# A change to a kernel

A Trainium2 kernel in raw Bass. Each change is traced through the code before it is run; then its result is given, and at the end why.

## The inputs

From the reference program:

~~~python
D_MODEL = 1024
BATCH = 1
SEQ = 2048
DEPTH = 1
N_MIXERS = 4
BLOCK = 128
EPS = 1e-6
SB_HEADS = 16
SB_HEAD_DIM = D_MODEL // SB_HEADS
SB_WIDTH = SB_HEADS * SB_HEAD_DIM
GM_WIDTH = 2 * D_MODEL
GM_CHUNK = 128
GM_GROUPS = 16
CV_WIDTH = 2 * D_MODEL
CV_KERNEL = 31
FX_HEADS = 16
FX_HEAD_DIM = D_MODEL // FX_HEADS
FX_WIDTH = FX_HEADS * FX_HEAD_DIM
kernel_name = "hybrid_sb_gmlp_conv_fox_trunk"
_drawn_inputs = setup_inputs
def setup_inputs(seed: int = 0) -> dict:
    key = jax.random.key(seed)
    ks = iter(jax.random.split(key, 32))
    nA, nB, nC, nD = _layer_counts()
    f32 = jnp.float32
    def nrm(shape, scale):
        return jax.random.normal(next(ks), shape, f32) * scale
    def gain(n, width):
        return 1.0 + nrm((n, width), 0.02)
    d_in = D_MODEL ** -0.5
    return {
        "x": nrm((BATCH, SEQ, D_MODEL), 1.0),
        "a_norm": gain(nA, D_MODEL),
        "a_w_in": nrm((nA, D_MODEL, 4 * SB_WIDTH), d_in),
        "a_w_out": nrm((nA, SB_WIDTH, D_MODEL), SB_WIDTH ** -0.5),
        "b_norm": gain(nB, D_MODEL),
        "b_w_in": nrm((nB, D_MODEL, 3 * GM_WIDTH), d_in),
        "b_v_ln_g": gain(nB, GM_WIDTH),
        "b_v_ln_b": nrm((nB, GM_WIDTH), 0.02),
        "b_w_s": nrm((nB, GM_GROUPS, GM_CHUNK, GM_CHUNK), GM_CHUNK ** -0.5),
        "b_b_s": 1.0 + nrm((nB, GM_GROUPS, GM_CHUNK), 0.1),
        "b_w_out": nrm((nB, GM_WIDTH, D_MODEL), GM_WIDTH ** -0.5),
        "c_norm": gain(nC, D_MODEL),
        "c_w_in": nrm((nC, D_MODEL, 3 * CV_WIDTH), d_in),
        "c_conv_w": nrm((nC, CV_KERNEL, CV_WIDTH), CV_KERNEL ** -0.5),
        "c_conv_b": nrm((nC, CV_WIDTH), 0.02),
        "c_ln_g": gain(nC, CV_WIDTH),
        "c_ln_b": nrm((nC, CV_WIDTH), 0.02),
        "c_w_out": nrm((nC, CV_WIDTH, D_MODEL), CV_WIDTH ** -0.5),
        "d_norm": gain(nD, D_MODEL),
        "d_w_in": nrm((nD, D_MODEL, 4 * FX_WIDTH + FX_HEADS), d_in),
        "d_b_f": 3.0 + nrm((nD, FX_HEADS), 0.5),
        "d_w_out": nrm((nD, FX_WIDTH, D_MODEL), FX_WIDTH ** -0.5),
        "final_norm": 1.0 + nrm((D_MODEL,), 0.02),
    }
def setup_inputs(seed=0):
    import zlib
    import numpy as np
    out = dict(_drawn_inputs(seed))
    spreads = {}
    factors = {'a_norm': 4.658, 'final_norm': 2.825}
    for name, (base, spread) in spreads.items():
        noise = np.random.default_rng([zlib.crc32(name.encode()), seed]).standard_normal(out[name].shape)
        drawn = base * np.exp(spread * noise) if base else spread * noise
        out[name] = __import__('jax').numpy.asarray(drawn.astype(out[name].dtype))
    for name, factor in factors.items():
        out[name] = (out[name] * factor).astype(out[name].dtype)
    return out
~~~

## The kernel

This version passes the check below. Parts that the changes do not touch are left out, as marked.

~~~python
import concourse.bass as bass
from concourse import mybir
from contextlib import ExitStack
F32 = mybir.dt.float32
F32R = mybir.dt.float32r
BF16 = mybir.dt.bfloat16
ALU = mybir.AluOpType
ACT = mybir.ActivationFunctionType
P = 128
S = 2048
D = 1024
H = 16
DH = D // H
KT = D // P
NB = S // P
CH = 512
NC = S // CH
CB = CH // P
EPS = 1e-6
Z_SCALE = DH ** -0.5
HD = D // 2
HH = H // 2
GB = 2
GT = GB * P
SCRATCH = 1024
KB = 1024
AT_IDENT = SCRATCH + 128
AT_HT_HI = AT_IDENT + 512
AT_HT_LO = AT_HT_HI + 64 * KB
BASE = AT_HT_LO + 64 * KB
AT_W = [(BASE + 8 * KB * b, BASE + 8 * KB * b + 4 * KB) for b in range(2)]
# ... lines 32 to 35 left out
AT_DV = BASE + 68 * KB
AT_OST = BASE + 80 * KB
AT_A = BASE + 84 * KB
AT_B = BASE + 86 * KB
AT_MASK = BASE + 88 * KB
AT_VT = BASE + 90 * KB
AT_SMALL = AT_VT + 512
AT_WV = [(BASE, BASE + 16 * KB), (BASE + 32 * KB, BASE + 48 * KB)]
# ... lines 44 to 59 stand in the diff
AT_GT0 = BASE + 32 * KB
AT_M_HI1 = BASE + 40 * KB
AT_M_LO1 = BASE + 48 * KB
AT_XAGAIN = BASE + 56 * KB
AT_NORM_ROW = BASE + 64 * KB
AT_JUNK2 = BASE + 68 * KB
AT_STAT2 = BASE + 70 * KB
def place(nc, name, shape, dt, offset):
    return nc.alloc_sbuf_tensor_at(name, shape, dt, offset=offset)
def as_f32(ap):
    return ap.bitcast(F32)
# ... lines 71 to 88 stand in the diff
NT = len(TILES)
NG = len(GROUPS)
GROUP_OF = {(TILES[t][0], TILES[t][1], c): g for g, (t, c) in enumerate(GROUPS)}
FIRST_G = [min(g for g, (t, _) in enumerate(GROUPS) if t == n) for n in range(NT)]
FINAL_G = [max(g for g, (t, _) in enumerate(GROUPS) if t == n) for n in range(NT)]
# ... lines 94 to 99 left out
STEPS = [(h, c, j, r) for h in range(H) for c in range(NC) for j in range(c, NC) for r in range(CB)]
HS = len(STEPS) // H
NS = len(STEPS)
LEAD_SCORES = 9
LEAD_TURN = 2
LEAD_SCAN = 6
# ... lines 106 to 112 stand in the diff
def done_step(g):
    n = -LEAD_SCORES - 1
    while filled(n) < (g + 1) * QPM:
        n += 1
# ... lines 117 to 126 stand in the diff
def sigma_block(m):
    _, c, j, r = STEPS[m]
    return CB - 1 - r if j == c else r
def turn_width(m):
    _, c, j, _ = STEPS[m]
    return (sigma_block(m) + 1) * P if j == c else CH
def chunk_end(m):
    h, c, j, r = STEPS[m]
# ... lines 135 to 150 stand in the diff
        nonlocal count
        ins.then_inc(chain, 1)
        count = count + 1
        dve.wait_ge(chain, count)
    link(nc.vector.reciprocal(recip, root))
    link(nc.vector.tensor_tensor(tmp, recip, recip, ALU.mult))
    link(nc.vector.tensor_tensor(tmp, tmp, mean_sq, ALU.mult))
# ... lines 158 to 164 stand in the diff
            return ctx.enter_context(nc.semaphore(name))
        def sems(name, count):
            return [sem(f"{name}{n}") for n in range(count)]
        ident = place(nc, "ident", [P, P], F32, AT_IDENT)
        hT_hi = place(nc, "hT_hi", [P, NC, KT, CH], F32R, AT_HT_HI)
        hT_lo = place(nc, "hT_lo", [P, NC, KT, CH], F32R, AT_HT_LO)
        wv_hi = [place(nc, f"wv_hi{f}", [P, KT, HD], F32R, AT_WV[f][0]) for f in range(2)]
        wv_lo = [place(nc, f"wv_lo{f}", [P, KT, HD], F32R, AT_WV[f][1]) for f in range(2)]
        wv_raw = [place(nc, f"wv_raw{f}", [P, KT, HD], F32, AT_WV[f][1]) for f in range(2)]
# ... lines 174 to 187 stand in the diff
        w_raw = [place(nc, f"w_raw{b}", [P, KT, P], F32, AT_W[b][1]) for b in range(2)]
        made_hi = place(nc, "made_hi", [P, CH], F32R, AT_A)
        made_lo = place(nc, "made_lo", [P, CH], F32R, AT_B)
        k_parts = place(nc, "k_parts", [P, S], F32R, AT_Y)
        q_parts = [place(nc, f"q_parts{n}", [P, CH], F32R, AT_X + 4 * KB * n) for n in range(2)]
        q_swapped = [place(nc, f"q_swapped{n}", [P, CH], F32R, AT_X + 4 * KB * n + 2 * KB) for n in range(2)]
        dv_head = place(nc, "dv_head", [P, NB, P], F32R, AT_DV)
# ... lines 195 to 200 left out
        og_hi = place(nc, "first_o_hi", [P, KT, GT], F32, AT_OG_HI)
        og_lo = place(nc, "first_o_lo", [P, KT, GT], F32, AT_OG_LO)
        gate = place(nc, "first_gate", [P, KT, GT], F32, AT_GATE)
# ... lines 204 to 206 left out
        t_ps = [pb(f"turn_ps{n}") for n in range(RT)]
        o_ps = pb("o_ps")
        p_ps = [pb(f"proj_ps{n}") for n in range(RP)]
        row_ps = z_ps + t_ps[:2]
        s_ident = sem("ident_ready")
# ... lines 212 to 217 stand in the diff
        s_sumsq = sem("sum_squares_ready")
        s_mean = sem("mean_square_ready")
# ... lines 220 to 226 stand in the diff
        s_v = sem("v_ready")
# ... lines 228 to 239 stand in the diff
        s_wraw = sems("w_raw_loaded", 2)
        s_whi = sem("w_hi_ready")
        s_wlo = sem("w_lo_ready")
        s_p = sem("projected")
        s_phi = sem("made_hi_ready")
# ... lines 245 to 251 stand in the diff
        s_r = sem("scan_ready")
# ... lines 253 to 255 left out
        s_dvused = sem("dv_chunk_used")
        s_o = sem("o_ready")
        s_ost = sem("o_evacuated")
# ... lines 259 to 274 stand in the diff
                def load_x(s):
# ... lines 276 to 278 left out
                def load_xT(s):
                    if s >= 3:
                        sp.wait_ge(s_hlo, s - 2)
# ... lines 282 to 303 stand in the diff
                    sp.dma_start(w_raw[t % 2][:], w_qkg[column_tile_index(TILES[t])]).then_inc(s_wraw[t % 2], 16)
                def load_k(h, j):
                    sp.wait_ge(s_gst, stores_through(GROUP_OF["k", h // 2, j]))
                    if h:
                        sp.wait_ge(s_z, STEPS.index((h - 1, j, j, CB - 1)) + 1)
                    rows, cols = slice(D + h * DH, D + (h + 1) * DH), slice(j * CH, (j + 1) * CH)
                    sp.dma_start(as_f32(k_parts[0:DH, cols]), qk_hi[rows, cols]).then_inc(s_k[j], 16)
                    sp.dma_start(as_f32(k_parts[DH:P, cols]), qk_lo[rows, cols]).then_inc(s_k[j], 16)
                def load_q(h, c):
                    sp.wait_ge(s_gst, stores_through(GROUP_OF["q", h // 2, c]))
                    before = (h, c - 2) if c >= 2 else (h - 1, c + 2)
                    if before[0] >= 0:
                        sp.wait_ge(s_z, STEPS.index((*before, NC - 1, CB - 1)) + 1)
                    rows, cols = slice(h * DH, (h + 1) * DH), slice(c * CH, (c + 1) * CH)
# ... lines 318 to 330 stand in the diff
                load_wv(0, 0)
# ... lines 332 to 341 left out
                for s in range(4, NB):
                    load_xT(s)
                    if s + 1 < NB:
                        load_x(s + 1)
# ... lines 346 to 383 stand in the diff
                        load_q(0, 1)
                    h, at = (n + HS // 2) // HS, (n + HS // 2) % HS - HS // 2
                    if h < H:
                        if h and at == -20:
                            load_k(h, 0)
                        if h and at == -19:
                            load_k(h, 1)
                        if h and at == -17:
# ... lines 392 to 408 stand in the diff
                            load_q(h, 3)
                    if WO_FROM <= n < WO_FROM + KT:
                        k = n - WO_FROM
# ... lines 412 to 464 stand in the diff
                    pe.wait_ge(s_chain, CHAIN * (s + 1))
                    if s >= len(row_ps):
                        pe.wait_ge(s_scaled, s - len(row_ps) + 1)
                    nc.tensor.transpose(row_ps[s % len(row_ps)][:, 0:P], scale[:, s:s + 1].to_broadcast([P, P]),
# ... lines 469 to 499 left out
                def project(start, stop):
                    for i in range(start, stop):
                        g, n = i // QPM, i % QPM
                        t, c = GROUPS[g]
                        if n == 0:
                            if g == FIRST_G[t]:
                                pe.wait_ge(s_wlo, t + 1)
                            if g < RP:
                                pe.wait_ge(s_vst, 2 * NB - RP + g + 1)
                            else:
                                pe.wait_ge(s_plo, g - RP + 1)
                        k, (a, b) = n // 3, ((w_hi, hT_hi), (w_hi, hT_lo), (w_lo, hT_hi))[n % 3]
                        last = nc.tensor.matmul(p_ps[g % RP][:], a[t % 2][:, k, :], b[:, c, k, :],
                                                start=(n == 0), stop=(n == QPM - 1))
                        if n == QPM - 1:
                            last.then_inc(s_p, 1)
# ... lines 516 to 529 left out
                def turn(m):
# ... lines 531 to 534 left out
                    for t in range(turn_width(m) // P):
                        lo = t * P if j == c else 0
                        last = nc.tensor.transpose(t_ps[m % RT][:, t * P:(t + 1) * P],
                                                   u_t[unit][t][:, r * P - lo:(r + 1) * P - lo], ident[:])
                    last.then_inc(s_t, 1)
                def weigh(m):
# ... lines 541 to 547 stand in the diff
                    pe.wait_ge(s_lo, m + 1)
                    weights = dv_head[:, j * CB + sigma_block(m), :]
                    nc.tensor.matmul(o_ps[:, 0:w], weights, rt_hi[m % RT][:, 0:w], start=begin, stop=False)
                    last = nc.tensor.matmul(o_ps[:, 0:w], weights, rt_lo[m % RT][:, 0:w], start=False, stop=end)
                    if end:
# ... lines 553 to 564 stand in the diff
                    if inside(n + LEAD_TURN):
                        if n + LEAD_TURN == RT - 1:
                            pe.wait_ge(s_vT, 1)
# ... lines 568 to 572 left out
            def _(act):
# ... lines 574 to 581 left out
                def h_hi(s):
                    c, tok = block_of(s)
                    act.wait_ge(s_scaled, s + 1)
# ... lines 585 to 591 stand in the diff
                    if v >= 2:
# ... lines 593 to 605 stand in the diff
                    act.wait_ge(s_p, g + 1)
                    if g:
                        act.wait_ge(s_gst, stores_through(g - 1))
                    if kind == "g":
                        nc.scalar.activation(as_f32(made_hi[:]), p_ps[g % RP][:], ACT.Sigmoid).then_inc(s_phi, 1)
# ... lines 611 to 632 left out
                def empty(e):
                    act.wait_ge(s_o, e + 1)
                    if e >= RO:
                        act.wait_ge(s_oout[e % RO], 32 * (e // RO))
                    nc.scalar.activation(o_st[e % RO][:], o_ps[:], ACT.Copy).then_inc(s_ost, 1)
                def store_o(e):
                    h, c = e // NC, e % NC
                    rows, cols = slice(h * DH, (h + 1) * DH), slice(c * CH, (c + 1) * CH)
# ... lines 641 to 650 stand in the diff
                h_hi(1)
# ... lines 652 to 654 left out
                root(2)
# ... lines 656 to 691 stand in the diff
                    ended = chunk_end(n - 1) if inside(n - 1) else None
                    if ended is not None:
                        empty(ended)
                    if inside(n + LEAD_SCORES):
                        stick(n + LEAD_SCORES)
# ... lines 697 to 702 left out
                    for g in GROUPS_DONE[n]:
# ... lines 704 to 709 stand in the diff
                        nc.scalar.activation(wo_hi[:, k, :], wo_raw[:, k, :], ACT.Copy).then_inc(s_wohi, 1)
            @block.vector
            def _(dve):
                def mean(s):
                    dve.wait_ge(s_sumsq, s + 1)
                    nc.vector.tensor_scalar(stat[:, s, 1:2], stat[:, s, 0:1], 1.0 / D, EPS, ALU.mult, ALU.add).then_inc(s_mean, 1)
                def chain(s):
# ... lines 717 to 723 stand in the diff
                def h_lo(s):
                    c, tok = block_of(s)
                    dve.wait_ge(s_hhi, s + 1)
                    nc.vector.tensor_tensor(hT_lo[:, c, :, tok], xt[s % 3][:], as_f32(hT_hi[:, c, :, tok]),
# ... lines 728 to 742 stand in the diff
                def made_low(g):
                    kind = TILES[GROUPS[g][0]][0]
                    dve.wait_ge(s_phi, g + 1)
                    if kind == "g":
                        nc.vector.tensor_tensor(as_f32(made_lo[:]), p_ps[g % RP][:], as_f32(made_hi[:]), ALU.mult).then_inc(s_plo, 1)
                    else:
                        nc.vector.tensor_tensor(made_lo[:], p_ps[g % RP][:], as_f32(made_hi[:]), ALU.subtract).then_inc(s_plo, 1)
                def scan(m):
# ... lines 751 to 753 left out
                    if j != c:
# ... lines 755 to 757 left out
                        dve.wait_ge(s_r, m - CB + 1)
                    dve.wait_ge(s_u, m + 1)
                    nc.vector.tensor_tensor_scan(u, u, other, start, ALU.mult, op).then_inc(s_r, 1)
                def lo(m):
                    w = turn_width(m)
# ... lines 763 to 768 stand in the diff
# ... lines 769 to 783 left out
                for s in range(2, NB):
# ... lines 785 to 788 left out
                    if s + 3 < NB:
# ... lines 790 to 808 stand in the diff
                    for g in GROUPS_DONE.get(n - 2, []):
                        made_low(g)
                    if inside(n + LEAD_SCAN):
                        scan(n + LEAD_SCAN)
                    if inside(n):
# ... lines 814 to 819 stand in the diff
                        nc.vector.tensor_tensor(wo_lo[:, k, :], wo_raw[:, k, :], as_f32(wo_hi[:, k, :]), ALU.subtract).then_inc(s_wolo, 1)
def output(nc, x, final_norm, o_hi, o_lo, g_dram, out, wo_hi, wo_lo, vT, s_oout, s_gst, first_hi, first_lo, gate1, s_gate1):
    with ExitStack() as ctx:
        def sem(name):
            return ctx.enter_context(nc.semaphore(name))
# ... lines 825 to 831 left out
        xt = place(nc, "x_again", [P, GB, D], F32, AT_XAGAIN)
# ... lines 833 to 835 left out
        yp = [[[ctx.enter_context(nc.psum_tensor(f"y_ps{p}{b}{f}", [P, CH], F32)) for f in range(2)]
               for b in range(GB)] for p in range(2)]
        s_norm = sem("final_norm_loaded")
# ... lines 839 to 841 left out
        s_gated = sem("gated")
# ... lines 843 to 866 left out
        with nc.Block() as block:
# ... lines 868 to 987 left out
            def _(act):
# ... lines 989 to 1021 left out
                for f in range(2):
                    cols = slice(f * CH, (f + 1) * CH)
                    act.wait_ge(s_out, n + 1 + f)
                    act.dma_start(out[n * P:(n + 1) * P, cols], xt[:, b, cols]).then_inc(s_stored[b] if f == 0 else s_last, 16)
# ... lines 1026 to 1036 stand in the diff
        def sem(name):
            return ctx.enter_context(nc.semaphore(name))
        vT = place(nc, "v_first_T", [P, KT, NB], F32, AT_VT)
        wo_hi = place(nc, "wo_hi", [P, KT, D], F32R, AT_WO_HI)
        wo_lo = place(nc, "wo_lo", [P, KT, D], F32R, AT_WO_LO)
        first_hi = place(nc, "gated_hi0", [P, KT, GT], F32R, AT_FIRST_HI)
        first_lo = place(nc, "gated_lo0", [P, KT, GT], F32R, AT_FIRST_LO)
        gate1 = place(nc, "gate1", [P, KT, GT], F32, AT_GATE1)
# ... lines 1045 to 1051 stand in the diff
    import numpy as np
# ... lines 1053 to 1055 left out
    w_v = w_in[:, 2 * D:3 * D].reshape(KT, P, D // CH, CH).transpose(2, 1, 0, 3)
    w_qkg = np.concatenate([w_in[:, :2 * D], w_in[:, 3 * D:]], axis=1).reshape(KT, P, 3 * KT, P).transpose(2, 1, 0, 3)
# ... lines 1058 to 1073 left out
~~~

## The check

Each version is built for the chip and then run in the instruction-level simulator with its race detector on. The run must end, and the outputs must be finite and agree with the reference within bounds. A version can fail by a data race, a semaphore race, a deadlock, NaN or inf, wrong values, a read of memory that it has not written, or a refusal by the build. The simulator fills memory that was never written with NaN and refuses most reads of bytes that still belong to an earlier tile.

## Change 1, to the kernel above

~~~diff
--- before.py
+++ after.py
@@ -44,16 +44,16 @@
 AT_XT = [BASE + 64 * KB, BASE + 68 * KB, BASE + 72 * KB]
 AT_XROW = [BASE + 76 * KB, BASE + 84 * KB]
 AT_VST = AT_OST
-AT_UNIT = [BASE + 16 * KB, BASE + 24 * KB, BASE + 64 * KB, BASE + 72 * KB]
-AT_JUNK = BASE + 91 * KB
+AT_JUNK = BASE + 92 * KB
 AT_VFIRST = AT_U + 16 * KB
+AT_PAIR = BASE + 76 * KB
 AT_WO_HI = AT_HT_HI
 AT_WO_LO = AT_HT_LO
-AT_FIRST_HI = AT_HT_HI + 32 * KB
-AT_FIRST_LO = AT_HT_HI + 40 * KB
-AT_OG_HI = AT_HT_HI + 48 * KB
-AT_OG_LO = AT_HT_HI + 56 * KB
+AT_OG_HI = AT_HT_HI + 32 * KB
+AT_OG_LO = AT_HT_HI + 40 * KB
 AT_GATE = AT_HT_LO + 32 * KB
+AT_FIRST_HI = AT_OG_LO
+AT_FIRST_LO = AT_GATE
 AT_GATE1 = AT_HT_LO + 40 * KB
 AT_OA = BASE
 AT_OB = BASE + 16 * KB
@@ -71,18 +71,21 @@
 QPM = 3 * KT
 LAST_G = KT - 2
 def column_tiles():
-    tiles = [("k", 0), ("q", 0), ("k", 1), ("q", 1), ("g", 0)]
-    for i in range(2, KT):
-        tiles += [("k", i), ("q", i), ("g", i - 1)]
-    return tiles + [("g", KT - 1)]
+    tiles = []
+    for i in range(KT):
+        tiles += [("k", i), ("q", i)]
+        if i >= 2:
+            tiles.append(("g", i - 2))
+    return tiles + [("g", i) for i in range(LAST_G, KT)]
 def projection_groups():
     number = {tile: n for n, tile in enumerate(TILES)}
     order = []
     for i in range(KT):
         k, q = number["k", i], number["q", i]
-        order += [(k, 0), (q, 0), (k, 1), (k, 2), (k, 3), (q, 1), (q, 2), (q, 3)]
-        if 0 < i < KT - 1:
-            order += [(number["g", i - 1], c) for c in range(NC)]
+        order += [(k, 0), (q, 0), (k, 1)] if i == 0 else [(k, 0), (k, 1), (q, 0)]
+        order += [(k, 2), (k, 3), (q, 1), (q, 2), (q, 3)]
+        if i >= 2:
+            order += [(number["g", i - 2], c) for c in range(NC)]
     return order + [(number["g", i], c) for c in range(NC) for i in (LAST_G, KT - 1)]
 TILES = column_tiles()
 GROUPS = projection_groups()
@@ -106,7 +109,7 @@
 RU, RZ, RT, RO, RP = 3, 2, 3, 2, 2
 BEFORE = 4
 LEAD_FILL = 6
-FILL_NUM, FILL_DEN = 18, 5
+FILL_NUM, FILL_DEN = 171, 50
 def filled(n):
     made = BEFORE * QPM + LEAD_FILL * min(n + 1 + LEAD_SCORES, LEAD_SCORES)
     return min(made + max(n + 1, 0) * FILL_NUM // FILL_DEN, NG * QPM)
@@ -117,10 +120,18 @@
     return n
 DONE = [done_step(g) for g in range(NG)]
 LOAD_W = {DONE[FINAL_G[t - 2]] + 1: t for t in range(2, NT)}
-HI_W = {n + 2: t for n, t in LOAD_W.items()}
-LO_W = {n + 4: t for n, t in LOAD_W.items()}
+HI_W = {n + 5: t for n, t in LOAD_W.items()}
+LO_W = {n + 7: t for n, t in LOAD_W.items()}
 GROUPS_DONE = {n: [g for g in range(BEFORE, NG) if DONE[g] == n] for n in range(-LEAD_SCORES, NS + 8)}
 WO_FROM = DONE[GROUP_OF["g", KT - 1, 1]] + 1
+def each_head(offsets):
+    return {max(HS * h + at, -LEAD_SCORES): (h, j) for h in range(H) for j, at in enumerate(offsets) if h or j > 1}
+PAIR_LOAD = each_head((-17, -14, -10, -3))
+PAIR_DIF = each_head((-14, -11, -7, 0))
+PAIR_HI = each_head((-12, -9, -5, 2))
+PAIR_LO = each_head((-10, -7, -3, 4))
+FIRST_FROM = max(DONE[GROUP_OF["g", KT - 1, 2]] + 1, NS - HS + 4 * CB + 3)
+FIRST_PARTS = 4
 def score_cols(m):
     _, c, j, r = STEPS[m]
     return r * P if j == c else 0
@@ -135,16 +146,6 @@
     return NC * h + c if j == NC - 1 and r == CB - 1 else None
 def inside(m):
     return 0 <= m < NS
-def unit_steps():
-    steps = []
-    for s in range(NB, 2 * NB + 3):
-        units = [(0, s - NB)] if s < 2 * NB else []
-        steps.append(units + ([(1, s - NB - 3)] if s >= NB + 3 else []))
-    return steps
-UNIT_STEPS = unit_steps()
-UNITS = [u for units in UNIT_STEPS for u in units]
-RV = 4
-UNIT_NUMBER = {u: e for e, u in enumerate(UNITS)}
 CHAIN = 5
 def rms_chain(nc, dve, chain, count, mean_sq, root, recip, tmp):
     def link(ins):
@@ -158,7 +159,7 @@
     link(nc.vector.tensor_scalar(tmp, tmp, -0.5, 1.5, ALU.mult, ALU.add))
     link(nc.vector.tensor_tensor(recip, recip, tmp, ALU.mult))
     return count
-def values_and_attention(nc, x, xT, a_norm, w_v, w_qkg, w_out, v_dram, qk_hi, qk_lo, g_dram, dv_dram, o_hi, o_lo,
+def values_and_attention(nc, x, xT, a_norm, w_v, w_qkg, w_out, v_dram, qk_hi, qk_lo, g_dram, o_hi, o_lo,
                          wo_hi, wo_lo, vT, s_oout, s_gst, first_hi, first_lo, gate1, s_gate1):
     with ExitStack() as ctx:
         def sem(name):
@@ -174,14 +175,13 @@
         xt = [place(nc, f"x_T{n}", [P, KT, P], F32, at) for n, at in enumerate(AT_XT)]
         xrow = [place(nc, f"x_rows{n}", [P, D], F32, at) for n, at in enumerate(AT_XROW)]
         vst = [place(nc, f"v_stage{n}", [P, HD], F32, AT_VST + 2 * KB * n) for n in range(2)]
-        va = [place(nc, f"v_here{n}", [P, HD], F32, at) for n, at in enumerate(AT_UNIT)]
-        vb = [place(nc, f"v_next{n}", [P, HD], F32, at + 2 * KB) for n, at in enumerate(AT_UNIT)]
-        dvp = [place(nc, f"dv_parts{n}", [P, HH, 2, DH], F32R, at + 4 * KB) for n, at in enumerate(AT_UNIT)]
+        va = [place(nc, f"v_here{n}", [P, CB, DH], F32, AT_PAIR + 2 * KB * n) for n in range(2)]
+        vb = [place(nc, f"v_next{n}", [P, CB, DH], F32, AT_PAIR + 2 * KB * n + KB) for n in range(2)]
         junk = place(nc, "square_junk", [P, D], BF16, AT_JUNK)
         norm_col = place(nc, "a_norm_col", [P, KT], F32, AT_SMALL)
         stat = place(nc, "stat", [P, NB, 4], F32, AT_SMALL + 32)
         scale = place(nc, "token_scale", [P, NB], F32, AT_SMALL + 32 + 256)
-        zeros = place(nc, "zeros", [DH // 2, D // (DH // 2)], F32, AT_SMALL + 352)
+        zeros = place(nc, "zeros", [H, DH], F32, AT_SMALL + 352)
         v_first = place(nc, "v_first_rows", [NB, D], F32, AT_VFIRST)
         w_hi = [place(nc, f"w_hi{b}", [P, KT, P], F32R, AT_W[b][0]) for b in range(2)]
         w_lo = [place(nc, f"w_lo{b}", [P, KT, P], F32R, AT_W[b][1]) for b in range(2)]
@@ -212,6 +212,7 @@
         s_norm = sem("norm_col_loaded")
         s_x = sems("x_loaded", 2)
         s_xT = sems("xT_loaded", 3)
+        s_wnormed = sem("w_raw_times_norm")
         s_wvraw = [sems(f"wv{f}_raw_loaded", 4) for f in range(2)]
         s_wvhi = sem("wv_hi_ready")
         s_wvlo = sem("wv_lo_ready")
@@ -220,7 +221,6 @@
         s_root = sem("root_ready")
         s_chain = sem("rms_chain")
         s_row = sem("scale_turned")
-        s_normed = sem("xT_times_norm")
         s_scaled = sem("xT_scaled")
         s_hhi = sem("hT_hi_ready")
         s_hlo = sem("hT_lo_ready")
@@ -228,12 +228,11 @@
         s_vst = sem("v_evacuated")
         s_vout = sems("v_stored", 2)
         s_zero = sem("zero_row_ready")
-        s_zout = sem("zero_row_stored")
-        s_va = sems("v_pair_loaded", RV)
+        s_zrow = sem("zero_row_stored")
+        s_va = sems("v_pair_loaded", 2)
         s_dif = sem("dv_ready")
         s_dhi = sem("dv_hi_ready")
         s_dlo = sem("dv_lo_ready")
-        s_dvout = sems("dv_stored", RV)
         s_vfirst = sem("v_first_loaded")
         s_vturned = sem("v_first_turned")
         s_vT = sem("v_first_ready")
@@ -245,7 +244,6 @@
         s_plo = sem("made_lo_ready")
         s_k = sems("k_chunk_loaded", NC)
         s_q = sems("q_chunk_loaded", 2)
-        s_dv = sems("dv_chunk_loaded", NC)
         s_const = sem("constants_ready")
         s_z = sem("scores_ready")
         s_u = sem("u_ready")
@@ -259,16 +257,24 @@
         s_woraw = sems("w_out_raw_loaded", KT)
         s_wohi = sem("w_out_hi_ready")
         s_wolo = sem("w_out_lo_ready")
-        s_group = sems("first_group_part_loaded", 2)
-        s_gated = sem("first_group_steps")
+        s_group = sem("first_group_loaded")
+        s_gsum = sem("first_group_summed")
+        s_gstart = sem("first_group_started")
+        s_gated = sem("first_group_gated")
+        s_ghi = sem("first_group_hi_ready")
         def block_of(s):
             return s // CB, slice((s % CB) * P, (s % CB + 1) * P)
+        def first_ks(part):
+            return range(part * KT // FIRST_PARTS, (part + 1) * KT // FIRST_PARTS)
         def quarter(q):
             return slice(2 * q, 2 * q + 2)
         def v_stored(eng, v):
-            eng.wait_ge(s_vout[v % 2], 16 * (v // 2 + 1))
-        def unit_stored(eng, e):
-            eng.wait_ge(s_dvout[e % RV], 16 * (e // RV + 1))
+            eng.wait_ge(s_vout[v % 2], sum(32 if n % NB else 16 for n in range(v % 2, v + 1, 2)))
+        def dv_free(eng, h, j):
+            if h and j < NC - 1:
+                eng.wait_ge(s_dvused, (NC - 1) * (h - 1) + j + 1)
+            if h and j == NC - 1:
+                eng.wait_ge(s_o, NC * h)
         with nc.Block() as block:
             @block.sync
             def _(sp):
@@ -282,22 +288,13 @@
                     sp.dma_start(xt[s % 3][:], xT[s]).then_inc(s_xT[s % 3], 16)
                 def load_wv(f, q):
                     sp.dma_start(wv_raw[f][:, quarter(q), :], w_v[f, :, quarter(q), :]).then_inc(s_wvraw[f][q], 16)
-                def load_unit(e):
-                    f, t = UNITS[e]
-                    v = NB * f + t
-                    cols = slice(f * HD, (f + 1) * HD)
-                    v_stored(sp, v)
-                    if t < NB - 1:
-                        v_stored(sp, v + 1)
-                    if e >= RV:
-                        unit_stored(sp, e - RV)
-                    sp.dma_start(va[e % RV][:], v_dram[t * P:(t + 1) * P, cols]).then_inc(s_va[e % RV], 16)
-                    sp.dma_start(vb[e % RV][:], v_dram[t * P + 1:(t + 1) * P + 1, cols]).then_inc(s_va[e % RV], 16)
-                def store_unit(e):
-                    f, t = UNITS[e]
-                    sp.wait_ge(s_dlo, e + 1)
-                    sp.dma_start(dv_dram[f * HH:(f + 1) * HH, :, t, :].rearrange("h p n -> p h n"),
-                                 as_f32(dvp[e % RV][:]).rearrange("p h a n -> p h (a n)")).then_inc(s_dvout[e % RV], 16)
+                def load_pair(h, j):
+                    d = NC * h + j
+                    if d >= 2:
+                        sp.wait_ge(s_dlo, d - 1)
+                    blocks = slice(j * CB, (j + 1) * CB)
+                    sp.dma_start(va[d % 2][:], v_dram[h, 0:P, blocks, :]).then_inc(s_va[d % 2], 16)
+                    sp.dma_start(vb[d % 2][:], v_dram[h, 1:P + 1, blocks, :]).then_inc(s_va[d % 2], 16)
                 def load_w(t):
                     if t >= 2:
                         sp.wait_ge(s_p, FINAL_G[t - 2] + 1)
@@ -318,13 +315,6 @@
                     for tile, top, bottom in ((q_parts, qk_hi, qk_lo), (q_swapped, qk_lo, qk_hi)):
                         sp.dma_start(as_f32(tile[c % 2][0:DH, :]), top[rows, cols]).then_inc(s_q[c % 2], 16)
                         sp.dma_start(as_f32(tile[c % 2][DH:P, :]), bottom[rows, cols]).then_inc(s_q[c % 2], 16)
-                def load_dv(h, j):
-                    if h and j < NC - 1:
-                        sp.wait_ge(s_dvused, (NC - 1) * (h - 1) + j + 1)
-                    if h and j == NC - 1:
-                        sp.wait_ge(s_o, NC * h)
-                    sp.dma_start(as_f32(dv_head[:, j * CB:(j + 1) * CB, :]),
-                                 dv_dram[h][:, j * CB:(j + 1) * CB, :]).then_inc(s_dv[j], 16)
                 load_x(0)
                 load_xT(0)
                 sp.dma_start(norm_col[:], a_norm).then_inc(s_norm, 16)
@@ -346,38 +336,27 @@
                     if s in (7, 9, 11, 13):
                         load_wv(1, (s - 7) // 2)
                 sp.wait_ge(s_zero, 1)
-                sp.dma_start(v_dram[S, :].rearrange("(a n) -> a n", a=DH // 2), zeros[:]).then_inc(s_zout, 16)
-                sp.wait_ge(s_hlo, NB)
+                sp.dma_start(v_dram[:, P, NB - 1, :], zeros[:]).then_inc(s_zrow, 16)
                 sp.wait_ge(s_v, NB)
                 load_w(0)
                 load_w(1)
-                sp.wait_ge(s_zout, 16)
-                e_load = e_store = 0
-                for units in UNIT_STEPS:
-                    ready = e_load
-                    for _ in units:
-                        load_unit(e_load)
-                        e_load += 1
-                    while e_store < ready:
-                        store_unit(e_store)
-                        e_store += 1
                 sp.wait_ge(s_v, 2 * NB)
-                sp.dma_start(v_first[:], v_dram[0:S, :].rearrange("(b p) n -> b p n", p=P)[:, 0, :]).then_inc(s_vfirst, 16)
-                while e_store < len(UNITS):
-                    store_unit(e_store)
-                    e_store += 1
-                for e in range(len(UNITS) - RV, len(UNITS)):
-                    unit_stored(sp, e)
+                for v in range(2 * NB - 2, 2 * NB):
+                    v_stored(sp, v)
+                sp.wait_ge(s_zrow, 16)
+                sp.dma_start(v_first[:].rearrange("t (h n) -> t h n", h=H),
+                             v_dram[:, 0, :, :].rearrange("h t n -> t h n")).then_inc(s_vfirst, 16)
+                load_pair(0, 0)
+                load_pair(0, 1)
                 load_k(0, 0)
                 load_q(0, 0)
                 load_k(0, 1)
-                load_dv(0, 0)
                 load_k(0, 2)
-                for j in range(1, NC):
-                    load_dv(0, j)
                 for n in range(-LEAD_SCORES, NS):
                     if n in LOAD_W:
                         load_w(LOAD_W[n])
+                    if n in PAIR_LOAD:
+                        load_pair(*PAIR_LOAD[n])
                     if n == DONE[GROUP_OF["k", 0, 3]] + 3:
                         load_k(0, 3)
                     if n == DONE[GROUP_OF["q", 0, 1]] + 3:
@@ -392,17 +371,9 @@
                             load_k(h, 2)
                         if h and at == -14:
                             load_q(h, 0)
-                        if h and at == -12:
-                            load_dv(h, 0)
-                        if h and at == -11:
-                            load_dv(h, 1)
                         if h and at == -9:
                             load_k(h, 3)
                             load_q(h, 1)
-                        if h and at == -7:
-                            load_dv(h, 2)
-                        if h and at == 1:
-                            load_dv(h, 3)
                         if at == 12:
                             load_q(h, 2)
                         if at == 19:
@@ -412,53 +383,30 @@
                         if k == 0:
                             sp.wait_ge(s_p, GROUP_OF["g", KT - 1, 1] + 1)
                         sp.dma_start(wo_raw[:, k, :], w_out[k * P:(k + 1) * P, :]).then_inc(s_woraw[k], 16)
-                    first_part = NS - HS + 3
-                    if n == first_part:
-                        sp.wait_ge(s_p, NG)
+                    if n == FIRST_FROM:
+                        sp.wait_ge(s_p, GROUP_OF["g", KT - 1, 2] + 1)
                         sp.wait_ge(s_gst, stores_through(GROUP_OF["g", KT - 1, 0]))
+                        sp.wait_ge(s_oout[0], 32 * ((H - 1) * NC // 2 + 1))
+                        sp.wait_ge(s_oout[1], 32 * (H - 1) * NC // 2)
+                        for tile, src in ((og_hi, o_hi), (og_lo, o_lo), (gate, g_dram)):
+                            sp.dma_start(tile[:], src[:, 0:GT].rearrange("(k p) t -> p k t", p=P)).then_inc(s_group, 16)
                         sp.dma_start(gate1[:], g_dram.rearrange("(k p) t -> p k t", p=P)[:, :, GT:2 * GT]).then_inc(s_gate1, 16)
-                        for par in range(2):
-                            sp.wait_ge(s_oout[par], 32 * (H - 2) * NC // 2)
-                    if n == NS - HS + 4 * CB + 3:
-                        sp.wait_ge(s_oout[0], 32 * ((H - 1) * NC // 2 + 1))
-                    if n in (first_part, NS - HS + 4 * CB + 3):
-                        part = int(n > first_part)
-                        k = slice(KT - 1, KT) if part else slice(0, KT - 1)
-                        rows = slice(k.start * P, k.stop * P)
-                        for tile, src in ((gate, g_dram), (og_hi, o_hi), (og_lo, o_lo)):
-                            sp.dma_start(tile[:, k, :], src[rows, 0:GT].rearrange("(k p) t -> p k t", p=P)).then_inc(s_group[part], 16)
             @block.gpsimd
             def _(pool):
                 nc.gpsimd.memset(ident[:], 0.0).then_inc(s_ident, 1)
                 pool.wait_ge(s_ident, 1)
                 nc.gpsimd.affine_select(out=ident[:], in_=ident[:], compare_op=ALU.not_equal, fill=1.0, base=0,
                                         pattern=[[-1, P]], channel_multiplier=1).then_inc(s_ident, 1)
-                pool.wait_ge(s_norm, 16)
-                for s in range(NB):
-                    pool.wait_ge(s_xT[s % 3], 16 * (s // 3 + 1))
-                    for k in range(KT):
-                        last = nc.gpsimd.tensor_scalar(xt[s % 3][:, k, :], xt[s % 3][:, k, :], norm_col[:, k:k + 1], None, ALU.mult)
-                    last.then_inc(s_normed, 1)
                 nc.gpsimd.memset(unbroken[:], 1.0).then_inc(s_const, 1)
                 pool.wait_ge(s_const, 1)
                 nc.gpsimd.affine_select(out=unbroken[:], in_=unbroken[:], compare_op=ALU.is_ge, fill=0.0, base=0,
                                         pattern=[[-1, CH]], channel_multiplier=1).then_inc(s_const, 1)
-                done = 0
-                def link(ins):
-                    nonlocal done
-                    done += 1
-                    ins.then_inc(s_gated, 1)
-                    pool.wait_ge(s_gated, done)
-                pool.wait_ge(s_vT, 1)
-                for part, k in enumerate((slice(0, KT - 1), slice(KT - 1, KT))):
-                    pool.wait_ge(s_group[part], 48)
-                    link(nc.gpsimd.tensor_tensor(og_hi[:, k, :], og_hi[:, k, :], og_lo[:, k, :], ALU.add))
-                    blocks = og_hi[:, k, :].rearrange("p k (b t) -> p k b t", t=P)
-                    start_v = vT[:, k, 0:GB].unsqueeze(3).to_broadcast([P, k.stop - k.start, GB, P])
-                    link(nc.gpsimd.tensor_tensor(blocks, blocks, start_v, ALU.add))
-                    link(nc.gpsimd.tensor_tensor(og_hi[:, k, :], og_hi[:, k, :], gate[:, k, :], ALU.mult))
-                    link(nc.gpsimd.tensor_copy(first_hi[:, k, :], og_hi[:, k, :]))
-                    link(nc.gpsimd.tensor_tensor(first_lo[:, k, :], og_hi[:, k, :], as_f32(first_hi[:, k, :]), ALU.subtract))
+                pool.wait_ge(s_norm, 16)
+                for t in range(NT):
+                    pool.wait_ge(s_wraw[t % 2], 16 * (t // 2 + 1))
+                    for k in range(KT):
+                        last = nc.gpsimd.tensor_scalar(w_raw[t % 2][:, k, :], w_raw[t % 2][:, k, :], norm_col[:, k:k + 1], None, ALU.mult)
+                    last.then_inc(s_wnormed, 1)
             @block.tensor
             def _(pe):
                 def turn_scale(s):
@@ -541,7 +489,7 @@
                     h, c, j, r = STEPS[m]
                     w = turn_width(m)
                     if c == 0 and r == 0:
-                        pe.wait_ge(s_dv[j], 16 * (h + 1))
+                        pe.wait_ge(s_dlo, NC * h + j + 1)
                     begin, end = j == c and r == 0, j == NC - 1 and r == CB - 1
                     if begin and NC * h + c:
                         pe.wait_ge(s_ost, NC * h + c)
@@ -553,12 +501,11 @@
                         last.then_inc(s_o, 1)
                     elif j == c and r == CB - 1:
                         last.then_inc(s_dvused, 1)
-                project(0, 2 * QPM)
+                project(0, filled(-LEAD_SCORES - 1))
                 pe.wait_ge(s_vfirst, 16)
                 for k in range(KT):
                     last = nc.tensor.transpose(t_ps[2][:, k * NB:(k + 1) * NB], v_first[:, k * P:(k + 1) * P], ident[0:NB, 0:NB])
                 last.then_inc(s_vturned, 1)
-                project(2 * QPM, filled(-LEAD_SCORES - 1))
                 for n in range(-LEAD_SCORES, NS):
                     if inside(n + LEAD_SCORES):
                         scores(n + LEAD_SCORES)
@@ -585,7 +532,9 @@
                     nc.scalar.activation(hT_hi[:, c, :, tok], xt[s % 3][:], ACT.Copy).then_inc(s_hhi, 1)
                 def wv_high(f, q):
                     act.wait_ge(s_wvraw[f][q], 16)
-                    nc.scalar.activation(wv_hi[f][:, quarter(q), :], wv_raw[f][:, quarter(q), :], ACT.Copy).then_inc(s_wvhi, 1)
+                    for k in range(2 * q, 2 * q + 2):
+                        last = nc.scalar.activation(wv_hi[f][:, k, :], wv_raw[f][:, k, :], ACT.Copy, scale=norm_col[:, k:k + 1])
+                    last.then_inc(s_wvhi, 1)
                 def empty_v(v):
                     f, t = v // NB, v % NB
                     act.wait_ge(s_v, v + 1)
@@ -593,13 +542,18 @@
                         v_stored(act, v - 2)
                     nc.scalar.activation(vst[v % 2][:], p_ps[v % 2][:], ACT.Copy).then_inc(s_vst, 1)
                     act.wait_ge(s_vst, v + 1)
-                    act.dma_start(v_dram[t * P:(t + 1) * P, f * HD:(f + 1) * HD], vst[v % 2][:]).then_inc(s_vout[v % 2], 16)
-                def dv_hi(e):
-                    act.wait_ge(s_dif, e + 1)
-                    nc.scalar.activation(dvp[e % RV][:, :, 0, :], va[e % RV][:].rearrange("p (h n) -> p h n", h=HH),
-                                         ACT.Copy).then_inc(s_dhi, 1)
+                    heads = slice(f * HH, (f + 1) * HH)
+                    rows = vst[v % 2][:].rearrange("p (h n) -> p h n", h=HH)
+                    act.dma_start(v_dram[heads, 0:P, t, :].rearrange("h p n -> p h n"), rows).then_inc(s_vout[v % 2], 16)
+                    if t:
+                        act.dma_start(v_dram[heads, P:P + 1, t - 1, :].rearrange("h p n -> p h n"), rows[0:1]).then_inc(s_vout[v % 2], 16)
+                def dv_hi(h, j):
+                    d = NC * h + j
+                    act.wait_ge(s_dif, d + 1)
+                    dv_free(act, h, j)
+                    nc.scalar.activation(dv_head[:, j * CB:(j + 1) * CB, 0:DH], va[d % 2][:], ACT.Copy).then_inc(s_dhi, 1)
                 def weight_hi(t):
-                    act.wait_ge(s_wraw[t % 2], 16 * (t // 2 + 1))
+                    act.wait_ge(s_wnormed, t + 1)
                     nc.scalar.activation(w_hi[t % 2][:], w_raw[t % 2][:], ACT.Copy).then_inc(s_whi, 1)
                 def made_high(g):
                     kind = TILES[GROUPS[g][0]][0]
@@ -641,10 +595,22 @@
                     act.wait_ge(s_ost, e + 1)
                     act.dma_start(o_hi[rows, cols], o_st[e % RO][0:DH, :]).then_inc(s_oout[e % RO], 16)
                     act.dma_start(o_lo[rows, cols], o_st[e % RO][DH:P, :]).then_inc(s_oout[e % RO], 16)
+                def first_start(part):
+                    act.wait_ge(s_gsum, part + 1)
+                    for k in first_ks(part):
+                        for b in range(GB):
+                            tok = slice(b * P, (b + 1) * P)
+                            last = nc.scalar.activation(og_hi[:, k, tok], og_hi[:, k, tok], ACT.Identity, bias=vT[:, k, b:b + 1])
+                    last.then_inc(s_gstart, 1)
+                def first_high(part):
+                    act.wait_ge(s_gated, part + 1)
+                    k = slice(first_ks(part).start, first_ks(part).stop)
+                    nc.scalar.activation(first_hi[:, k, :], og_hi[:, k, :], ACT.Copy).then_inc(s_ghi, 1)
                 square(0)
                 root(0)
                 square(1)
                 root(1)
+                act.wait_ge(s_norm, 16)
                 wv_high(0, 0)
                 h_hi(0)
                 wv_high(0, 1)
@@ -656,36 +622,29 @@
                 square(3)
                 root(3)
                 square(4)
-                e = 0
-                for s in range(2, 2 * NB + 3):
+                for s in range(2, 2 * NB + 2):
                     if s + 2 < NB:
                         root(s + 2)
                     if s < NB:
                         h_hi(s)
                     if s + 3 < NB:
                         square(s + 3)
-                    if s - 2 < 2 * NB:
-                        empty_v(s - 2)
+                    empty_v(s - 2)
                     if s in (9, 11, 13, 15):
                         wv_high(1, (s - 9) // 2)
-                    if s in (NB + 1, NB + 2):
-                        weight_hi(s - NB - 1)
-                    if NB <= s < 2 * NB + 2:
-                        for _ in UNIT_STEPS[s - NB]:
-                            dv_hi(e)
-                            e += 1
+                    if s in (NB + 3, NB + 5):
+                        weight_hi((s - NB - 3) // 2)
                 made_high(0)
                 store_made(0)
-                dv_hi(e)
                 made_high(1)
                 store_made(1)
-                act.wait_ge(s_vturned, 1)
-                nc.scalar.activation(vT[:].rearrange("p k b -> p (k b)"), t_ps[2][:, 0:KT * NB], ACT.Copy).then_inc(s_vT, 1)
+                dv_hi(0, 0)
+                dv_hi(0, 1)
                 for g in range(2, BEFORE):
                     made_high(g)
                     store_made(g)
-                for e in range(len(UNITS) - RV, len(UNITS)):
-                    unit_stored(act, e)
+                act.wait_ge(s_vturned, 1)
+                nc.scalar.activation(vT[:].rearrange("p k b -> p (k b)"), t_ps[2][:, 0:KT * NB], ACT.Copy).then_inc(s_vT, 1)
                 for v in range(2 * NB - 2, 2 * NB):
                     v_stored(act, v)
                 for n in range(-LEAD_SCORES, NS + 2):
@@ -704,6 +663,14 @@
                         made_high(g)
                     if n in HI_W:
                         weight_hi(HI_W[n])
+                    if n in PAIR_HI:
+                        dv_hi(*PAIR_HI[n])
+                    part = (n - FIRST_FROM - 5) // 2
+                    if 0 <= part < FIRST_PARTS and (n - FIRST_FROM) % 2:
+                        first_start(part)
+                    part = (n - FIRST_FROM - 8) // 2
+                    if 0 <= part < FIRST_PARTS and (n - FIRST_FROM) % 2 == 0:
+                        first_high(part)
                     k = (n - WO_FROM - 3) // 3
                     if (n - WO_FROM) % 3 == 0 and 0 <= k < KT:
                         act.wait_ge(s_woraw[k], 16)
@@ -717,7 +684,7 @@
                     dve.wait_ge(s_root, s + 1)
                     rms_chain(nc, dve, s_chain, CHAIN * s, stat[:, s, 1:2], stat[:, s, 2:3], scale[:, s:s + 1], stat[:, s, 3:4])
                 def scaled(s):
-                    dve.wait_ge(s_normed, s + 1)
+                    dve.wait_ge(s_xT[s % 3], 16 * (s // 3 + 1))
                     dve.wait_ge(s_row, s + 1)
                     row = row_ps[s % len(row_ps)][:, 0:P].unsqueeze(1).to_broadcast([P, KT, P])
                     nc.vector.tensor_tensor(xt[s % 3][:], xt[s % 3][:], row, ALU.mult).then_inc(s_scaled, 1)
@@ -728,15 +695,20 @@
                                             ALU.subtract).then_inc(s_hlo, 1)
                 def wv_low(f, q):
                     dve.wait_ge(s_wvhi, 4 * f + q + 1)
-                    nc.vector.tensor_tensor(wv_lo[f][:, quarter(q), :], wv_raw[f][:, quarter(q), :],
-                                            as_f32(wv_hi[f][:, quarter(q), :]), ALU.subtract).then_inc(s_wvlo, 1)
-                def dif(e):
-                    dve.wait_ge(s_va[e % RV], 32 * (e // RV + 1))
-                    nc.vector.tensor_tensor(va[e % RV][:], vb[e % RV][:], va[e % RV][:], ALU.subtract).then_inc(s_dif, 1)
-                def dv_low(e):
-                    dve.wait_ge(s_dhi, e + 1)
-                    nc.vector.tensor_tensor(dvp[e % RV][:, :, 1, :], va[e % RV][:].rearrange("p (h n) -> p h n", h=HH),
-                                            as_f32(dvp[e % RV][:, :, 0, :]), ALU.subtract).then_inc(s_dlo, 1)
+                    for k in range(2 * q, 2 * q + 2):
+                        last = nc.vector.scalar_tensor_tensor(wv_lo[f][:, k, :], wv_raw[f][:, k, :], norm_col[:, k:k + 1],
+                                                              as_f32(wv_hi[f][:, k, :]), ALU.mult, ALU.subtract)
+                    last.then_inc(s_wvlo, 1)
+                def dif(h, j):
+                    d = NC * h + j
+                    dve.wait_ge(s_va[d % 2], 32 * (d // 2 + 1))
+                    nc.vector.tensor_tensor(va[d % 2][:], vb[d % 2][:], va[d % 2][:], ALU.subtract).then_inc(s_dif, 1)
+                def dv_low(h, j):
+                    d = NC * h + j
+                    dve.wait_ge(s_dhi, d + 1)
+                    blocks = slice(j * CB, (j + 1) * CB)
+                    nc.vector.tensor_tensor(dv_head[:, blocks, DH:P], va[d % 2][:], as_f32(dv_head[:, blocks, 0:DH]),
+                                            ALU.subtract).then_inc(s_dlo, 1)
                 def weight_lo(t):
                     dve.wait_ge(s_whi, t + 1)
                     nc.vector.tensor_tensor(w_lo[t % 2][:], w_raw[t % 2][:], as_f32(w_hi[t % 2][:]), ALU.subtract).then_inc(s_wlo, 1)
@@ -763,6 +735,18 @@
                     dve.wait_ge(s_hi, m + 1)
                     nc.vector.tensor_tensor(rt_lo[m % RT][:, 0:w], t_ps[m % RT][:, 0:w],
                                             as_f32(rt_hi[m % RT][:, 0:w]), ALU.subtract).then_inc(s_lo, 1)
+                def first_sum(part):
+                    dve.wait_ge(s_group, 48)
+                    k = slice(first_ks(part).start, first_ks(part).stop)
+                    nc.vector.tensor_tensor(og_hi[:, k, :], og_hi[:, k, :], og_lo[:, k, :], ALU.add).then_inc(s_gsum, 1)
+                def first_gate(part):
+                    dve.wait_ge(s_gstart, part + 1)
+                    k = slice(first_ks(part).start, first_ks(part).stop)
+                    nc.vector.tensor_tensor(og_hi[:, k, :], og_hi[:, k, :], gate[:, k, :], ALU.mult).then_inc(s_gated, 1)
+                def first_low(part):
+                    dve.wait_ge(s_ghi, part + 1)
+                    k = slice(first_ks(part).start, first_ks(part).stop)
+                    nc.vector.tensor_tensor(first_lo[:, k, :], og_hi[:, k, :], as_f32(first_hi[:, k, :]), ALU.subtract)
                 nc.vector.memset(zeros[:], 0.0).then_inc(s_zero, 1)
                 mean(0)
                 chain(0)
@@ -790,19 +774,15 @@
                         mean(s + 3)
                     if s in (9, 11, 13, 15):
                         wv_low(1, (s - 9) // 2)
-                e = 0
-                for s, units in enumerate(UNIT_STEPS[:-1]):
-                    for n in range(len(units)):
-                        dif(e + n)
-                    for n in range(len(units)):
-                        dv_low(e + n)
-                    e += len(units)
-                    if s in (1, 2):
-                        weight_lo(s - 1)
+                weight_lo(0)
+                weight_lo(1)
                 made_low(0)
-                dif(e)
-                dv_low(e)
-                for g in range(1, BEFORE):
+                made_low(1)
+                dif(0, 0)
+                dif(0, 1)
+                dv_low(0, 0)
+                dv_low(0, 1)
+                for g in range(2, BEFORE):
                     made_low(g)
                 dve.wait_ge(s_const, 2)
                 for n in range(-LEAD_SCORES, NS + 2):
@@ -814,6 +794,19 @@
                         lo(n)
                     if n in LO_W:
                         weight_lo(LO_W[n])
+                    if n in PAIR_DIF:
+                        dif(*PAIR_DIF[n])
+                    if n in PAIR_LO:
+                        dv_low(*PAIR_LO[n])
+                    part = (n - FIRST_FROM - 5) // 2
+                    if 0 <= part < FIRST_PARTS and (n - FIRST_FROM) % 2:
+                        first_sum(part)
+                    part = (n - FIRST_FROM - 7) // 2
+                    if 0 <= part < FIRST_PARTS and (n - FIRST_FROM) % 2:
+                        first_gate(part)
+                    part = (n - FIRST_FROM - 9) // 2
+                    if 0 <= part < FIRST_PARTS and (n - FIRST_FROM) % 2:
+                        first_low(part)
                     k = (n - WO_FROM - 6) // 3
                     if (n - WO_FROM) % 3 == 0 and 0 <= k < KT:
                         dve.wait_ge(s_wohi, k + 1)
@@ -1026,11 +1019,10 @@
 def stick_breaking_layer(nc, x, xT, a_norm, w_v, w_qkg, w_out, final_norm, out):
     def scratch(name, shape, dt):
         return nc.dram_tensor(name, shape, dt, kind="Internal").ap()
-    v_dram = scratch("v_rows", [S + 1, D], F32)
+    v_dram = scratch("v_rows", [H, P + 1, NB, DH], F32)
     qk_hi = scratch("qk_hi_cols", [2 * D, S], F32)
     qk_lo = scratch("qk_lo_cols", [2 * D, S], F32)
     g_dram = scratch("gate_cols", [D, S], F32)
-    dv_dram = scratch("dv_parts_dram", [H, P, NB, P], F32)
     o_hi = scratch("o_hi_cols", [D, S], F32)
     o_lo = scratch("o_lo_cols", [D, S], F32)
     with ExitStack() as ctx:
@@ -1045,7 +1037,7 @@
         s_oout = [sem(f"o_stored{n}") for n in range(RO)]
         s_gst = sem("made_stored")
         s_gate1 = sem("gate1_loaded")
-        values_and_attention(nc, x, xT, a_norm, w_v, w_qkg, w_out, v_dram, qk_hi, qk_lo, g_dram, dv_dram, o_hi, o_lo,
+        values_and_attention(nc, x, xT, a_norm, w_v, w_qkg, w_out, v_dram, qk_hi, qk_lo, g_dram, o_hi, o_lo,
                              wo_hi, wo_lo, vT, s_oout, s_gst, first_hi, first_lo, gate1, s_gate1)
         output(nc, x, final_norm, o_hi, o_lo, g_dram, out, wo_hi, wo_lo, vT, s_oout, s_gst, first_hi, first_lo, gate1, s_gate1)
 def kernel(**inputs):
~~~

### Trace

1. Hunks in order.
- Addresses: `AT_UNIT` goes, `AT_JUNK` moves to BASE+92K, `AT_PAIR` is BASE+76K, and `first_hi`/`first_lo` alias `og_lo`/`gate`.
- Tile and group order: gate tiles come two pairs later. `FILL` becomes 171/50, `HI_W`/`LO_W` are +5/+7, and `PAIR_*` and `FIRST_*` tables appear.
- Unit steps, `dv_dram`, `s_dv`, `s_dvout` and `s_normed` go; `s_wnormed`, `s_gsum`, `s_gstart` and `s_ghi` arrive.
- SP: pair loads replace unit loads and stores; `v_dram` becomes [H,129,NB,64]; one first-group load.
- Pool: scales `w_raw` instead of `xt`; first-group arithmetic leaves it.
- PE: `weigh` waits on `s_dlo`; the `v_first` transposes follow four groups.
- ACT and DVE: norm is folded into `wv`; the dv split is written into `dv_head`; the first-group steps are spread over the loop.

2. Space. `zeros` starts at BASE+90K+512+352 and takes 256 bytes, so it ends at 90K+1120, below the junk at 92K. Junk takes 2048 bytes and ends at BASE+94K. BASE = 1024+128+512+131072 = 132736; plus 96256 = 228992. The Trainium skill gives 224 KiB active per partition, 229376, so 384 bytes remain. The 16 KiB scratch reserve it names is not this kernel's figure: `SCRATCH = 1024`, and the starting layout already reached 227968. Pair buffers fill 76K–80K, between `dv_head` (68K–76K) and `o_st` (80K–84K). Old contents there are `xrow[0]`, consumed before all `s_v`.

3. Does the new `v_dram` hold what is read? Block t writes rows 0:P at index t, and for t>0 its first row goes to row P at t-1. `zeros` fills row P at 15. So `vb - va` is v[next]-v[here], with zero after the last token. Every element of rows 1:P+1 has a writer. The count is 16 for v=0 and v=16, otherwise 32. SP waits for both parities in full and for `s_zrow` before `v_first` and the pairs.

4. Norm. ACT waits `s_norm`, writes `wv_hi` = raw*norm, and DVE's `scalar_tensor_tensor` forms raw*norm-hi in place; `s_wvhi` orders it. For QKG, Pool waits `s_wraw`, scales eight disjoint slices and increments on the last. Each Q7 core works in order, so the last instruction's completion covers the earlier ones. `weight_hi` waits `s_wnormed, t+1`, and `weight_lo` waits `s_whi`. A reload waits `s_p` through `FINAL_G[t-2]`. hT now carries no norm, but both its consumers have normed weights.

5. Dv ring. d=0,1 are loaded in the prelude. For h=0, j=2 load/dif/hi/lo fall at -9,-7,-5,-3 and j=3 at -3,0,2,4. Middle head 7: j=0 at 263,266,268,270 and j=1 at 266,269,271,273; j=2 loads at 270 waiting `s_dlo` ≥ 29, which is (7,0), done in DVE step 270. DVE does not need that load until 273. Last, (15,3): 597,600,602,604. Its first `weigh` is local step 12, so 612.
Can ACT overwrite a chunk still in use? j=0..2 finish at local 3, 19, 31, giving `s_dvused` 3(h-1)+j+1; j=3 waits `s_o` ≥ 4h. `dv_low` follows through `s_dhi`. This closes.

6. Prelude. PE projects 96 matmuls, four groups. Groups 2 and 3 need `s_plo` 1 and 2; DVE does `made_low(0)` and `made_low(1)` before `dif`. ACT does its two `dv_hi` before `made_high(2)`, and these need only loads and `dif`. `t_ps[2]` is then filled and copied after `s_vturned`; PE waits `s_vT` before `turn(2)`. No cycle.

7. Weight timing. New tiles run k0 q0 k1 q1 k2 q2 g0 …, k7=19, q7=20, g5=21, g6=22, g7=23. Tile 3: FINAL_G[1]=7, DONE=12, load 13, hi 18, lo 20; group 10 starts at n=26. Tile 8: two groups lie between, 14 steps. The narrowest is tile 23: FINAL_G[21]=87 and FIRST_G[23]=89.
- filled(572)=150+1959=2109, filled(573)=2113 ≥ 2112, so DONE[87]=573.
- Load at 574, `weight_hi` at 579, `weight_lo` at 581.
- filled(579)=2133 and filled(580)=2137, so project reaches matmul 2136 at step 580 and waits `s_wlo` ≥ 24 there.

So PE in step 580 waits for something DVE issues in step 581. Can DVE get there? `made_low` has nothing for 579 (DONE[88]=580). `scan(587)` needs `stick(587)`, ACT step 578. `lo(581)` waits `s_hi` ≥ 582; `turn(582)` is issued in PE step 580 if it precedes project, and `turn(581)` belongs to step 579. ACT issues `weight_hi(23)` in 579.

8. The rest depends on the ACT step that issues the rt_hi copy. If copy 581 is issued in ACT step 580, ACT needs only `scores(589)`, PE step 580, which precedes project in the printed order, and the cycle is open. If it comes in step 581 after `stick(590)`, that needs `scores(590)`, PE step 581, and the engines lock. Those lines (697–702) are left out, so this is not decided. The rate 3.42 keeps a 24-matmul group at no fewer than seven steps, the spacing the first case needs. The printed lines show no closed cycle.

9. First group. DONE[93]=615, so FIRST_FROM = max(616, 619) = 619. SP waits `s_p` ≥ 94: chunk 2 of hT (32K–48K) is finished by both last gate tiles, since the last groups run chunk by chunk. `s_gst` covers group 89, hence every gate tile's chunk 0. `s_oout[0]` ≥ 992 is e=60; `s_oout[1]` ≥ 960 is e=59; `empty(62)` and `empty(61)` wait for those same counts, so no later increment stands in.
Sum runs at 624…630, start at 624…630 on ACT, gate at 626…632, hi at 627…633, low at 628…634. `first_high(part)` overwrites `og_lo` after its sum, through `s_gsum`, `s_gstart`, `s_gated`. `first_low(part)` overwrites `gate` after the multiply, through `s_ghi`. `first_low` has no increment, but `lo(635)`…`lo(639)` follow on the same in-order queue and PE waits `s_lo` 640 before its block ends. All are DVE or ACT in SBUF; legal.

10. WO. DONE[91]=601, WO_FROM=602; hi copies end at 626, lo at 629, within the loop to 641. Last projection DONE[95]=629; `made_low` at 631. Queries for heads 14 and 15 (group 83, DONE 545) precede load step 579.

11. Weighing: memory reuse, counts and values close. The riskiest access is tile 23's weights, needed by PE at 580 and issued by DVE at 581; `pe.wait_ge(s_wlo, t + 1)` orders the data, while the risk is deadlock through the unseen ACT placement. As no printed line closes that cycle, the forecast is a pass, with a hang as the main alternative.

Verdict before the run: it passes the check (chance of passing: 66 in 100).

### Result

The version passed the check.

## Why change 1 passed

A near version failed with a data race:

~~~text
RaceCondition: Single-core race (core 0)
WRITE(v_stage1_70) without proper synchronization with prior op READ(v_stage1_70) that updates v_first_rows_stored to 16, but this WRITE only waited on v_first_rows_stored >= 0. The prior op is SDMA packets on HWDGE queue of Activation (qActDynamicHW) engines 0,1,2,3,4,5,6,7 (#2 on engine 0).
Prior Instruction I-11585 : ACT DMACopy out=[dt.float32@v_rows_set+131072:[[132096, 8], [1, 1], [1, 64]]] in=[dt.float32@v_stage1_70_set:[[512, 1], [64, 8], [1, 64]]] queue=qActDynamicHW mode=Copy oob_is_err=True cce_op=AluOpType.bypass single_packet=False ant_dge_precooked=False  update:S[v_first_rows_stored]+=16
[cut]
~~~

From that version to this one (the hunks that bear on the fault; 2 others are left out):

~~~diff
--- before.py
+++ after.py
@@ -227,5 +229,5 @@
         s_vout = sems("v_stored", 2)
         s_zero = sem("zero_row_ready")
-        s_vrow = sem("v_first_rows_stored")
+        s_zrow = sem("zero_row_stored")
         s_va = sems("v_pair_loaded", 2)
         s_dif = sem("dv_ready")
@@ -268,5 +270,5 @@
             return slice(2 * q, 2 * q + 2)
         def v_stored(eng, v):
-            eng.wait_ge(s_vout[v % 2], 16 * (v // 2 + 1))
+            eng.wait_ge(s_vout[v % 2], sum(32 if n % NB else 16 for n in range(v % 2, v + 1, 2)))
         def dv_free(eng, h, j):
             if h and j < NC - 1:
@@ -335,5 +337,5 @@
                         load_wv(1, (s - 7) // 2)
                 sp.wait_ge(s_zero, 1)
-                sp.dma_start(v_dram[:, P, NB - 1, :], zeros[:]).then_inc(s_vrow, 16)
+                sp.dma_start(v_dram[:, P, NB - 1, :], zeros[:]).then_inc(s_zrow, 16)
                 sp.wait_ge(s_v, NB)
                 load_w(0)
@@ -342,5 +344,5 @@
                 for v in range(2 * NB - 2, 2 * NB):
                     v_stored(sp, v)
-                sp.wait_ge(s_vrow, 16 * (2 * (NB - 1) + 1))
+                sp.wait_ge(s_zrow, 16)
                 sp.dma_start(v_first[:].rearrange("t (h n) -> t h n", h=H),
                              v_dram[:, 0, :, :].rearrange("h t n -> t h n")).then_inc(s_vfirst, 16)
@@ -545,5 +547,5 @@
                     act.dma_start(v_dram[heads, 0:P, t, :].rearrange("h p n -> p h n"), rows).then_inc(s_vout[v % 2], 16)
                     if t:
-                        act.dma_start(v_dram[heads, P:P + 1, t - 1, :].rearrange("h p n -> p h n"), rows[0:1]).then_inc(s_vrow, 16)
+                        act.dma_start(v_dram[heads, P:P + 1, t - 1, :].rearrange("h p n -> p h n"), rows[0:1]).then_inc(s_vout[v % 2], 16)
                 def dv_hi(h, j):
                     d = NC * h + j
@@ -646,5 +648,4 @@
                 for v in range(2 * NB - 2, 2 * NB):
                     v_stored(act, v)
-                act.wait_ge(s_vrow, 16 * (2 * (NB - 1) + 1))
                 for n in range(-LEAD_SCORES, NS + 2):
                     ended = chunk_end(n - 1) if inside(n - 1) else None
~~~

The likeliest break is `vst`. With `v_dram` laid out by head, `empty_v` starts a second DMA from the same buffer when `if t:` holds, and `vst[v % 2]` is rewritten two values later. The only guard is `v_stored(act, v - 2)`. Its count is now `sum(32 if n % NB else 16 ...)`, and the second DMA increments `s_vout[v % 2]`. So v=3 waits for 32, both DMAs of v=1. v=30 waits for 448 (13 values at 32, two at 16), and v=31 for 480. No later store of that parity is issued before the wait, so nothing else can supply the count.

In the near version that DMA incremented `s_vrow`, while `v_stored` counted `16 * (v // 2 + 1)`. The message names it: a read of `v_stage1` whose destination in `v_rows` has offset 131072 = 128·16·64 and stride 132096 = 129·1024, which is v=1. The write "only waited on v_first_rows_stored >= 0". ACT's wait on `s_vrow` stood only after all `empty_v` calls.

In the kernel before the change, each `vst` had one store, so 16 per use was exact. The rule comes from the code and the message: the wait before overwriting must cover every DMA that reads the buffer. The DMA skill page adds that only the full count means the data has landed.

The trace in hindsight. The forecast was right. No step that the verdict rests on is false. In step 1, "two pairs later" holds only as a gate tile's distance from its own pair: against the old order a gate tile moves back by one pair (g0 from tile 4 to tile 6). Step 3 has the gap that matters: it recounts 16 for v=0 and v=16 and 32 otherwise, but uses this only for SP's read of `v_dram`. It never names ACT's overwrite of `vst`, so the risk the near version exposes was closed only in part. Step 11 names tile 23's weights instead.

Steps 7 and 8 rest partly on left-out lines: the per-step `project` call and the rt_hi copy are not printed. Their numbers (DONE[87]=573, load 574, lo 581, group 89 at 580) recount correctly. The pass settles for the simulator that no lock-up occurs at 580; the chip was not run.

To carry over. When a change adds a second DMA that reads a reused staging buffer, check that the wait before the next write to that buffer, not just the wait of the data's final reader, counts both DMAs at first, middle and last use.
